# A change to a kernel

A Trainium2 kernel in Tile. Each change is traced through the code before it is run; then its result is given, and at the end why.

## The inputs

From the reference program:

~~~python
D_MODEL = 1024
BATCH = 1
SEQ = 1024
DEPTH = 1
DEC_BATCH = 8
DEC_SEQ = 16
PAST_LEN = 1024
CHUNK = 64
Q_BLOCK = 128
M_EXPAND = 2
D_INNER = M_EXPAND * D_MODEL
M_HEADDIM = 64
M_HEADS = D_INNER // M_HEADDIM
M_GROUPS = 8
M_HPG = M_HEADS // M_GROUPS
D_STATE = 128
CONV_K = 4
CONV_DIM = D_INNER + 2 * M_GROUPS * D_STATE
SSD_CHUNK = CHUNK
A_HEADS = 16
A_HEADDIM = 64
D_ATTN = A_HEADS * A_HEADDIM
IN_SIZES = (D_INNER, CONV_DIM, M_HEADS, D_ATTN, D_ATTN, D_ATTN, A_HEADS, D_ATTN, D_MODEL, D_MODEL)
D_IN = D_INNER + CONV_DIM + M_HEADS + 4 * D_ATTN + A_HEADS + 2 * D_MODEL
DN_ALPHA = (2 * DEPTH) ** 0.25
DN_BETA = (8 * DEPTH) ** -0.25
LN_EPS = 1e-5
RMS_EPS = 1e-5
kernel_name = 'hybrid_ssd_fox_stream_step'
~~~

The reference program's inputs, by name, type and shape:

~~~text
x_prompt: float32 [1, 1024, 1024]
x_sample: float32 [8, 16, 1024]
cache_k: float32 [1, 8, 1024, 16, 64]
cache_v: float32 [1, 8, 1024, 16, 64]
cache_logf: float32 [1, 8, 1024, 16]
state_ssm: float32 [1, 8, 32, 64, 128]
state_conv: float32 [1, 8, 3, 4096]
w_in: float32 [1, 1024, 12336]
conv_w: float32 [1, 4, 4096]
conv_b: float32 [1, 4096]
dt_bias: float32 [1, 32]
a_log: float32 [1, 32]
d_skip: float32 [1, 32]
mnorm_w: float32 [1, 2048]
b_f: float32 [1, 16]
b_merge: float32 [1, 2048]
w_br_m: float32 [1, 2048, 1024]
w_br_a: float32 [1, 1024, 1024]
w_out: float32 [1, 1024, 1024]
ln_g: float32 [1, 1024]
ln_b: float32 [1, 1024]
~~~

## The kernel

This version passes the check below. Parts that the changes do not touch are left out, as marked.

~~~python
from contextlib import ExitStack
import numpy as np
import concourse.bacc as bacc
import concourse.bass as bass
import concourse.tile as tile
from concourse import mybir
from concourse._compat import with_exitstack
from concourse.bass_utils import run_bass_kernel_spmd
F32 = mybir.dt.float32
F32R = mybir.dt.float32r
BF16 = mybir.dt.bfloat16
AF = mybir.ActivationFunctionType
# ... lines 13 to 15 left out
P = 128
# ... lines 17 to 38 left out
        at = {"z0": Z0 + 256 * g, "z1": Z0 + 256 * g + 128, "x0": XS0 + 256 * g, "x1": XS0 + 256 * g + 128,
              "b": B0 + 128 * g, "c": C0 + 128 * g}
# ... lines 41 to 67 left out
        at = 0
# ... lines 69 to 113 left out
def trunk_step(ctx: ExitStack, tc: tile.TileContext, I, O):
    nc = tc.nc
    ve, ac, po, te, sy = nc.vector, nc.scalar, nc.gpsimd, nc.tensor, nc.sync
    dr = ctx.enter_context(tc.tile_pool(name="dr", bufs=1, space=DRAM))
# ... lines 118 to 125 left out
        return pt_pool.get(tag, ps).tile([P, 512], F32, tag=tag, name=name, bufs=lazy.get("bufs", {}).get(tag, 2))
# ... lines 127 to 143 left out
    t_d = dr.tile([32, P, 1024], F32, name="t_d")
# ... lines 145 to 152 left out
    todo = [(I["wt"][i], scale, 1024) for i, (_, scale) in enumerate(in_tiles())]
# ... lines 154 to 165 left out
    def split(more=True):
# ... lines 167 to 171 left out
        with tc.high_priority(6000):
            if scale is None:
                ac.copy(hi[:, :cols], raw[:, :cols])
                lazy.get("sub", po).tensor_tensor(lo[:, :cols], raw[:, :cols], hi[:, :cols].bitcast(F32), ALU.subtract)
            else:
                ac.mul(hi[:, :cols], raw[:, :cols], scale)
                ve.scalar_tensor_tensor(lo[:, :cols], raw[:, :cols], scale, hi[:, :cols].bitcast(F32),
                                        ALU.mult, ALU.subtract)
# ... lines 180 to 223 left out
        at, w = CONST_COLS[n]
# ... lines 225 to 243 left out
    SUMS = ("T1", "T2", "T4", "T3")
    def weights_of(p, which):
        return I["wbr"][4 + 2 * p + which + 4 * (p // 4)]
    def sum_of(r, p, name):
        out, x, y = {"T1": ("B11", "B12", "B11"), "T2": ("B11", "B22", "B11"), "T4": ("B21", "B21", "B11"),
                     "T3": ("B12", "B22", "B12")}[name]
        ve.tensor_tensor(r[p, out], r[p, x], r[p, y], ALU.subtract)
        return r[p, out]
    def sums_in_values():
        r, made = {}, {}
        def load_raw(p):
            for n in ("B11", "B12", "B22", "B21"):
                t = r[p, n] = vp.tile([P, 512], F32, tag="wvr", name=f"ws{n}_{p}", bufs=4)[:]
                i = 512 * int(n[1]) - 512
                sy.dma_start(t, weights_of(p, int(n[2]) - 1)[:, i:i + 512])
        load_raw(0)
        yield
        for at in range(14):
            if at >= 2:
                for i, t in enumerate(made[at - 2][1:]):
                    sy.dma_start(t_d[at - 2][:, 512 * i:512 * i + 512], t.bitcast(F32))
            if 1 <= at <= 12:
                x, h, l = made[at - 1]
                ac.copy(h, x)
                po.tensor_tensor(l, x, h.bitcast(F32), ALU.subtract)
                if at % 4 == 0 and at < 12:
                    load_raw(at // 4)
            if at < 12:
                h, l = (vp.tile([P, 2 * CW], F32R, tag="xr", name=f"wt{at}{x}", bufs=3)[:, 0:512] for x in "hl")
                made[at] = (sum_of(r, at // 4, SUMS[at % 4]), h, l)
            yield
    def CP(n):
        at, w = CONST_COLS[n]
        return cpro[:, at:at + w]
    def load_x(c, k, n):
# ... lines 279 to 282 left out
        ve.tensor_tensor(X[c][1][:, ks, :], xr[:, 0:n], X[c][0][:, ks, :].bitcast(F32), ALU.subtract)
    def load_wv(k, n):
# ... lines 285 to 288 left out
        ve.tensor_tensor(wv[k][1][:, ns], raw[:], wv[k][0][:, ns].bitcast(F32), ALU.subtract)
# ... lines 290 to 292 left out
        te.matmul(d, xh, wh, start=(k == 0), stop=False)
        te.matmul(d, xh, wl, start=False, stop=False)
        te.matmul(d, xl, wh, start=False, stop=(k == KT - 1))
# ... lines 296 to 304 left out
    with tc.manual_schedule():
# ... lines 306 to 328 left out
        ve.tensor_tensor(wd[:, :, 1, :], raw, wd[:, :, 0, :].bitcast(F32), ALU.subtract)
# ... lines 330 to 378 left out
        for _ in sums:
# ... lines 380 to 383 left out
    def tables():
# ... lines 385 to 395 left out
        yield 1
# ... lines 397 to 406 left out
        for n in (13, 11, 9, 7, 5, 3, 1):
            ve.tensor_tensor(pl[:], pl[:], s2[:], ALU.mult)
            ve.tensor_scalar(pl[:], pl[:], 1.0 / n, None, ALU.add)
        ve.tensor_tensor(pl[:], pl[:], s[:], ALU.mult)
        ve.tensor_scalar(uf, uf, 0.0, None, ALU.max)
        ve.scalar_tensor_tensor(uf, pl[:], 2.0, uf, ALU.mult, ALU.add)
        uv = u[:]
        ve.tensor_copy(dtm[:], uv[:, :, 0:32])
        ve.scalar_tensor_tensor(catm[:, :, 0:32], dtm[:], -1.0,
                                alog[:, None, :].to_broadcast([P, 9, 32]), ALU.mult, ALU.mult)
        ve.tensor_scalar(catm[:, :, 32:48], uv[:, :, 32:48], -1.0, None, ALU.mult)
        sy.dma_start(O["logf"], catm[:, :, 32:48])
        yield 8
        ve.memset(sfx[:, SEQ:SEQ + 1], 0.0)
        for q in range(1, -1, -1):
            d = pt("u", f"sfx{q}")
            for j in range(4):
                te.matmul(d[:, j * P:(j + 1) * P], clf[:, 4 * q + j, :], CP("trige"), start=True, stop=True)
            for j in range(3, -1, -1):
                b = 4 * q + j
                ve.tensor_scalar(sfx[:, b * P:(b + 1) * P], d[:, j * P:(j + 1) * P],
                                 sfx[:, (b + 1) * P:(b + 1) * P + 1], None, ALU.add)
            yield 4
        po.tensor_scalar(nsf[:], sfx[:, 1:SEQ + 1], -1.0, None, ALU.mult)
        sy.dma_start(cs_d[:, 0:SEQ], nsf[:])
        yield 20
        cf = catm[:].rearrange("p b c -> p (b c)")
        q1 = pt("y", "q1")
        te.matmul(q1[:, :384], C("tri"), cf[:, :384], start=True, stop=True)
        te.matmul(q1[:, 384:432], C("bd"), cf[:, 384:432], start=True, stop=True)
        q1v = q1[:, :432].rearrange("p (b c) -> p b c", c=48)
        ve.tensor_scalar(nacum[:], q1v[:, :, 0:32], -1.0, None, ALU.mult)
        ve.tensor_copy(ckt[:], q1v[:, 0:8, 32:48])
        ac.activation(xac[:], q1v[:, 8, 0:32], AF.Exp)
        yield 2
        q2 = pt("y", "q2")
        te.matmul(q2[:, :384], CP("trigt"), cf[:, :384], start=True, stop=True)
        te.matmul(q2[:, 384:432], CP("bdgt"), cf[:, 384:432], start=True, stop=True)
        q2v = q2[:, :432].rearrange("p (b c) -> p b c", c=48)
        ac.activation(wdt[:], q2v[:, :, 0:32], AF.Exp)
        ma = pp.tile([P, 8, 32], F32, name="ma")
        ve.tensor_tensor(ma[:], catm[:, 8:9, 0:32].to_broadcast([P, 8, 32]),
                         C("smask")[:, :, None].to_broadcast([P, 8, 32]), ALU.mult)
        yield 2
        q3 = pt("y", "q3")
        te.matmul(q3[:, :384], fones[:], cf[:, :384], start=True, stop=True)
        q3v = q3[:, :384].rearrange("p (b c) -> p b c", c=48)
        ve.memset(pre[:, 0, :], 0.0)
        for b in range(1, 8):
            ve.tensor_tensor(pre[:, b, :], pre[:, b - 1, :], q3v[:, b - 1, 32:48], ALU.add)
        ve.tensor_tensor(ckt[:], ckt[:], pre[:], ALU.add)
        ac.activation(ea[:], q3v[:, :, 0:32], AF.Exp)
        yield 2
        q4 = pt("y", "q4")
        te.matmul(q4[:, :256], fones[:], ma[:].rearrange("p b h -> p (b h)"), start=True, stop=True)
        ac.activation(eas[:], q4[:, :256].rearrange("p (b h) -> p b h", h=32), AF.Exp)
        yield 2
        for c in range(NCH):
            d = pt("t", f"fm{c}")
            for j in range(3):
                b = 3 * c + j
                te.matmul(d[:48, j * P:(j + 1) * P], catm[:, b, :], C("tri") if b < 8 else C("bd"),
                          start=True, stop=True)
            ac.copy(acf[:, ch(c)], d[0:32, :CW])
            sy.dma_start(ac_d[:, ch(c)], acf[:, ch(c)])
            if c == 2:
                ve.tensor_copy(ff[:], d[32:48, 256:384])
            yield 3
        csv = cs_d[:].rearrange("(hp b e) k -> hp b e k", b=8, e=2)
        for b in range(8):
            sy.dma_start(csv[:, b, :, SEQ:], ff[:])
    def sums_aside(pool):
        r, made = {}, []
        def load_raw(p):
            for j, names in enumerate((("B11", "B21"), ("B12", "B22"))):
                t = pool.tile([P, 1024], F32, tag=f"ws{j}", name=f"ws{p}_{j}", bufs=2)
                sy.dma_start(t[:], weights_of(p, j))
                r[p, names[0]], r[p, names[1]] = t[:, 0:512], t[:, 512:1024]
        def parts(p, i, x):
            o = pool.tile([P, 1024], F32R, tag="wt", name=f"wt{p}_{i}", bufs=3)
            ac.copy(o[:, 0:512], x)
            po.tensor_tensor(o[:, 512:1024], x, o[:, 0:512].bitcast(F32), ALU.subtract)
            sy.dma_start(t_d[4 * p + i], o[:].bitcast(F32))
# ... lines 490 to 496 stand in the diff
                t = s[name] = pool.tile([P, 512], F32, tag="wq", name=f"wq{p}_{i}", bufs=6)[:]
                ve.tensor_copy(t[:, 0:1], lazy["token"])
                ve.tensor_tensor(t, r[p, x], s[y] if y in s else r[p, y], ALU.subtract)
# ... lines 500 to 509 stand in the diff
            lazy["token"] = t[:, 0:1]
            next(lazy["aside"], None)
    def conv_dense(ct, name, sconv, nconv):
        out, raws_ = [], []
        def evac(c, d):
            raw = spa.tile([P, PAD + 256 + 8 * SW], F32, tag="raw", name=f"raw{name}_{c}", bufs=5)
            acc = spa.tile([P, CW], F32, tag="acc", name=f"acc{name}_{c}", bufs=16)
            n = CW if c < 2 else 256
            w3, bias = cw[:, ct, 3:4], cb[:, ct:ct + 1]
            if c == 0:
                po.memset(raw[:, 0:PAD], 0.0)
            else:
                po.tensor_copy(raw[:, 0:PAD], raws_[-1][:, CW:CW + PAD])
            ac.copy(raw[:, PAD:PAD + n], d[:, :n])
            ac.activation(acc[:], d, AF.Identity, bias=bias, scale=w3)
            parts = [(acc[:, :n], lambda j: raw[:, j:j + n])]
            if c == 2:
                sv = raw[:, PAD + 256:].rearrange("p (b w) -> p b w", w=SW)
                po.tensor_copy(sv[:, :, 0:3], sconv.rearrange("p (b w) -> p b w", w=3))
                ac.copy(sv[:, :, 3:], d[:, 256:].rearrange("p (b w) -> p b w", w=16))
                parts.append((acc[:, 256:].rearrange("p (b w) -> p b w", w=16), lambda j: sv[:, :, j:j + 16]))
                po.tensor_copy(nconv[:, 0:3], raw[:, 256:259])
                po.tensor_copy(nconv[:, 3:].rearrange("p (b w) -> p b w", w=3), sv[:, :, 16:])
            for a, src in parts:
                for j in range(3):
                    ve.scalar_tensor_tensor(a, src(j), cw[:, ct, j:j + 1], a, ALU.mult, ALU.add)
            ac.activation(raw[:, :CW], acc[:], AF.Tanh)
            ve.scalar_tensor_tensor(acc[:], raw[:, :CW], 1.0, acc[:], ALU.add, ALU.mult)
            raws_.append(raw)
            aside(acc)
            out.append(acc)
        dense(X, evac)
        return out
    def silu_dense(pool, tag, name, bufs, whole=None):
        out = []
        def evac(c, d):
            if whole is None:
                z = pool.tile([P, CW], F32, tag=tag, name=f"{name}_{c}", bufs=bufs)[:]
            else:
                z = whole[:, ch(c)]
            ac.activation(z, d, AF.Tanh)
            ve.scalar_tensor_tensor(z, z, 1.0, d, ALU.add, ALU.mult)
            out.append(z)
            aside(z)
        dense(X, evac)
        return out
    def group_dense(g):
        sconv = spa.tile([P, 4, 24], F32, tag="sconv", name=f"sconv{g}", bufs=2)
        nconv = spa.tile([P, 4, 27], F32, tag="nconv", name=f"nconv{g}", bufs=2)
        sy.dma_start(sconv[:], I["state_conv"][g])
        ct = dict(x0=(2 * g, 0), x1=(2 * g + 1, 1), b=(16 + g, 2), c=(24 + g, 3))
        r = {}
        for n in GROUP_ORDER:
            if n[0] == "z":
                r[n] = silu_dense(spa, "z", f"z{g}{n}", 9)
            else:
                i, at = ct[n]
                r[n] = conv_dense(i, f"{g}{n}", sconv[:, at, :], nconv[:, at, :])
        sy.dma_start(O["conv"][g], nconv[:])
        return r
    squares = {}
    def square_sums(g, tag):
        sqs = squares.pop(g)
        pss = pt(tag, f"ss{g}")
        for c in range(NCH):
            te.matmul(pss[32 * c:32 * c + 32, :CW], ones[:], sqs[:, c, :], start=True, stop=True)
        return pss
    def square_rows(g, pss):
        srow = lazy["spb"].tile([P, CW], F32, tag="yt", name=f"srow{g}", bufs=2)
        ac.copy(srow[:96, :], pss[:96, :CW])
        for c in range(NCH):
            sy.dma_start(ss_d[g:g + 1, ch(c)], srow[32 * c:32 * c + 1, :])
    def group(g, r):
        sp = lazy["spb"]
        xs, z, Bf, Cf = [r["x0"], r["x1"]], [r["z0"], r["z1"]], r["b"], r["c"]
        s0 = sp.tile([P, 8, 256], F32, tag="s0", name=f"s0_{g}", bufs=1)
        sy.dma_start(s0[:], I["state_ssm"][g])
        hs = slice(4 * g, 4 * g + 4)
        Y = 2.25
        st = {"S": None}
        xdt, wx, bt, Sb, mm, ces, yps, cbms = {}, {}, {}, {}, {}, {}, {}, {}
        sq = {}
        def transp(b):
# ... lines 593 to 610 left out
            ve.tensor_tensor(bl, tp[:, 256:384], bh.bitcast(F32), ALU.subtract)
            ac.copy(wh, wv)
            po.tensor_tensor(wl, wv, wh.bitcast(F32), ALU.subtract)
            sy.dma_start(up_d[g], parts[:].bitcast(F32))
        def stack():
            stk = sp.tile([112, 4, 384], F32R, tag="stk", name=f"stk{g}", bufs=1)
            src = up_d[g].rearrange("(q i t) c -> i t q c", q=4, i=2)
            for i in range(2):
                for r, (b0, w0) in enumerate(((0, 256), (0, 512), (128, 256))):
# ... lines 620 to 635 left out
        def states(c):
            blks = range(3 * c, min(3 * c + 3, 8))
            dS = []
            for j, b in enumerate(blks):
# ... lines 640 to 750 left out
        def sample_state(ups):
            sv = s0[:].rearrange("p (h q i) c -> p h i q c", h=2, i=2)
            for (h, i), up in ups.items():
                part = sv[:, h, i]
                ve.tensor_tensor(part, part, up[:].rearrange("p (q c) -> p q c", q=2), ALU.add)
                yield Y / 4
        rows(0, 0)
        rows(0, 1)
        for c in range(NCH):
            for j in range(3):
                transp(3 * c + j)
                yield Y
                if c and j == 0:
# ... lines 764 to 766 left out
                    yield 2 * Y
            cbt(c)
            yield Y
            if c == 2:
                st["stk"] = stack()
                yield Y
            decay(c, 0)
            yield Y
            states(c)
            yield Y
# ... lines 777 to 783 left out
            yield Y
        yield Y + 1
        ups = readout(2)
        yield 2 * Y
        yield from sample_state(ups)
# ... lines 789 to 793 left out
    def gate_dense(j, pool, tag, bufs, queue=sy):
# ... lines 795 to 802 left out
    def q_and_gate(hp):
# ... lines 804 to 809 left out
        def evac_q(c, d):
            a, b = halves(c)
            ac.copy(qh[:, b], d[:, a])
            ve.tensor_tensor(ql[:, b], d[:, a], qh[:, b].bitcast(F32), ALU.subtract)
# ... lines 814 to 821 left out
    def keys(hp, r):
# ... lines 823 to 826 left out
        def evac_k(c, d):
# ... lines 828 to 834 left out
            ve.tensor_tensor(kl[:, b], d[:, a], kh[:, b].bitcast(F32), ALU.subtract)
# ... lines 836 to 839 left out
    def load(what, hp, half, i):
        if hp < 8:
            t = lazy["fp"].tile([P, 4, 512], F32, tag="kv", name=f"{what}c{hp}_{half}_{i}", bufs=3)
            ac.dma_start(t[:], I["cache_" + what][hp, half, i])
            kvs.append(t)
    def pair(hp, r):
# ... lines 846 to 860 left out
        def scores(j, i):
# ... lines 862 to 867 left out
            for x in range(2):
# ... lines 869 to 871 left out
                for at, (kk, qq) in enumerate(((kh, qh), (kh, ql), (kl, qh))):
# ... lines 873 to 910 left out
        def share(unit, js):
# ... lines 912 to 917 left out
            for i, j in enumerate(js):
                mb[j] = t[:, i]
        def less(j, part, parts):
# ... lines 921 to 923 left out
            ve.tensor_tensor(w, w, mb[j][:, :, None, :].to_broadcast([P, 2, k1 - k0, 256]), ALU.subtract)
# ... lines 925 to 928 left out
        def values(*js):
            o = pt("u", f"o{hp}_{js[0]}")
            for at, j in reversed(list(enumerate(js))):
# ... lines 932 to 966 left out
        def s_scores(half):
# ... lines 968 to 982 left out
            for at, (ks, src) in enumerate(((slice(0, SEQ), old[:].rearrange("p i k -> p (i k)")),
# ... lines 984 to 1028 left out
        before = lazy.pop("after", None)
# ... lines 1030 to 1033 left out
        plan = [
# ... lines 1035 to 1048 left out
            (25.5, 0.0, (last, 3), (load, "v", hp, 0, 1), (load_vt,)),
# ... lines 1050 to 1058 left out
            (37.2, 0.0, (weights, 2, 0, 3), (load, "k", hp, 1, 0)),
            (38.4, 0.0, (weights, 2, 1, 3)),
            (39.8, 0.0, (weights, 2, 2, 3), (load, "k", hp, 1, 1), (s_bias, 1)),
            (45.7, 4.4, (values, 2), (scores, 1, 0), (scores, 1, 1), (least, 1, 0)),
            (46.0, 0.0, (load, "v", hp, 1, 0)),
# ... lines 1064 to 1067 left out
            (58.9, 0.0, (load, "v", hp, 1, 1)),
# ... lines 1069 to 1073 left out
            (69.0, 0.0, (weights, 1, 0, 2), (load, "k", hp + 1, 0, 0)),
            (70.4, 0.0, (weights, 1, 1, 2)),
            (71.8, 0.0, (weights, 0, 0, 1)),
            (74.8, 7.4, (values, 0, 1), (sums, 1), (s_values, 1, 0), (s_values, 1, 1), (sums, 0), (s_norm, 1), (load, "k", hp + 1, 0, 1)),
            (81.0, 0.0, (load, "v", hp + 1, 0, 0)),
# ... lines 1079 to 1082 left out
        for i, (at, cost, *fns) in enumerate(plan):
            if i:
                yield (at - plan[i - 1][0]) / TICK
# ... lines 1086 to 1095 left out
    for _ in lazy.pop("aside"):
# ... lines 1097 to 1126 left out
    load("k", 0, 0, 0)
    load("k", 0, 0, 1)
    load("v", 0, 0, 0)
# ... lines 1130 to 1148 left out
    mp = m2.enter_context(tc.tile_pool(name="mp", bufs=1, reuse_waits="tile"))
# ... lines 1150 to 1153 left out
    def parted(slots, i, y):
        for c in range(NCH):
            h, l = slots[c][0][:, i, :], slots[c][1][:, i, :]
            ac.copy(h, y[:, ch(c)])
            ve.tensor_tensor(l, y[:, ch(c)], h.bitcast(F32), ALU.subtract)
    def load_rows(slots, delay, pace):
        ys = []
        for kt in range(4):
            ys.append(mp.tile([P, T], F32, tag="yr", name=f"yr0{kt}", bufs=4))
            sy.dma_start(ys[kt][:], ya_d[kt])
        yield delay
        for i in range(4):
            parted(slots, i, ys[i])
            yield pace
# ... lines 1168 to 1183 left out
    with tc.manual_schedule():
        flow.start(load_rows(A0, 5, 2))
        flow.step()
        after = lazy.pop("after")
        flow.after(2, after[0])
        flow.after(4, after[1])
        for j in range(GATES_SSD + 7 + GATES_FOX, 16):
            gate_dense(j, mp, "gt", 2)
        flow.drain()
    ps_stack.close()
    pt_pool.update(dict.fromkeys("tyu", ctx.enter_context(
        tc.tile_pool(name="psm", bufs=1, space=PSUM, reuse_waits="tile"))))
    lazy["bufs"] = {}
    banks += ["t", "y", "u"]
    sums_stack, raw_stack = ExitStack(), ExitStack()
    slot = {}
    ROWS = [range(4, 12), (0, 1, 2, 3, 12, 13, 14, 15)]
    def put(name, i, src):
        (h, l), at = slot[name]
        ac.copy(h[:, at + i, :], src)
        ve.tensor_tensor(l[:, at + i, :], src, h[:, at + i, :].bitcast(F32), ALU.subtract)
    c0, c1, c2 = (ch(c) for c in range(NCH))
    s4 = {}
    def send(kt, rb, pool=mp, tag="rsb"):
        y = mp.tile([P, T], F32, tag="yr", name=f"yr1{kt}", bufs=4)
        sy.dma_start(y[:], ym_d[kt])
        if kt % 2 == 0:
            rb[0] = pool.tile([P, T], F32, tag=tag, name=f"rsb{kt}", bufs=1)
            sy.dma_start(rb[0][:], rs_d[kt // 2:kt // 2 + 1, :].to_broadcast([P, T]))
        return y
    def scaled(kt, y, rb):
        ve.scalar_tensor_tensor(y[:], y[:], mcol[:, kt:kt + 1], rb[0][:], ALU.mult, ALU.mult)
    def first_rows(v):
        kts = ROWS[v]
        rb = [None]
        return [send(kts[0], rb, *(() if v else (lazy["f0"], "gs"))), send(kts[1], rb)], rb
    def load_sums(v, pair_=None):
        Xb = x_slots(f"ym{v}")
        slot.update({"A11": (Xb[0], 0), "A12": (Xb[0], 4), "A22": (Xb[1], 0), "S1": (Xb[1], 4),
                     "D1": (Xb[2], 0), "D2": (Xb[2], 4)})
        kts = ROWS[v]
        pair_, rb = pair_ or first_rows(v)
        for i in range(4):
            y0, y1 = pair_
            scaled(kts[2 * i], y0, rb)
            scaled(kts[2 * i + 1], y1, rb)
            if i < 3:
                pair_ = [send(kts[2 * i + 2], rb), send(kts[2 * i + 3], rb)]
            for name, y, c in (("D1", y0, c2), ("A11", y0, c0), ("D2", y1, c2), ("A12", y1, c0), ("A22", y1, c1)):
                put(name, i, y[:, c])
            yield 4
            ve.tensor_tensor(y1[:, c1], y0[:, c1], y1[:, c1], ALU.add)
            put("S1", i, y1[:, c1])
            ve.tensor_tensor(y0[:, c1], y0[:, c0], y0[:, c1], ALU.subtract)
            ve.tensor_tensor(y0[:, c0], y1[:, c1], y0[:, c0], ALU.subtract)
            if i < 2:
                s4[i] = mp.tile([P, CW], F32, tag="s4", name=f"s4_{v}{i}", bufs=2)[:]
                ve.tensor_tensor(s4[i], y1[:, c0], y0[:, c0], ALU.subtract)
            else:
                s4[i] = y1[:, c0]
            if i == 0:
                if v == 0:
                    for fn in after[2:]:
                        fn()
                    fox_stack.close()
                    lazy["sums"] = sums_stack.enter_context(tc.tile_pool(name="sums", bufs=1, side="right", reuse_waits="tile"))
                    lazy["raw"] = raw_stack.enter_context(tc.tile_pool(name="rawp", bufs=1, reuse_waits="tile"))
                for n in ("S2", "S3"):
                    slot[n] = (tuple(lazy["sums"].tile([P, 4, CW], F32R, tag=f"{n}{x}", name=f"{n}{x}{v}") for x in "hl"), 0)
            put("S3", i, y0[:, c1])
            put("S2", i, y0[:, c0])
            if i >= 2:
                ve.tensor_tensor(s4[i], s4[i], y0[:, c0], ALU.subtract)
            yield 4
    ORDERS = (("B11", "B21", "T1", "T2", "T4", "B12", "B22", "T3"),
              ("B11", "B21", "T1", "T2", "B12", "B22", "T4", "T3"))
    PIECES = [ORDERS[i] for i in (0, 0, 0, 0, 0, 0, 0, 1)]
    raw = {}
    def load_pair(p, which):
        q = sy
        if which == 0:
            t = wp.tile([P, 1024], F32, tag="wr", name=f"wu{p}", bufs=1)
            q.dma_start(t[:], weights_of(p, 0))
            raw[p, "B11"], raw[p, "B21"] = t[:, 0:512], t[:, 512:1024]
        else:
            for i, n in enumerate(("B12", "B22")):
# ... lines 1270 to 1275 stand in the diff
        yc = mp.tile([P, CW], F32, tag=("gt", "s4")[i % 2], name=f"yc1{i}", bufs=2)[:]
        sy.dma_start(y, ya_d[4 + i][:, 0:2 * CW])
        sy.dma_start(yc, ya_d[4 + i][:, ch(2)])
        rows2.append((y, yc))
    pieces, coming = [], []
    def prepare():
        n = len(pieces)
        if n >= lazy["limit"]:
            return
        p, name = n // 8, PIECES[n // 8][n % 8]
        t = wp.tile([P, 1024], F32R, tag=("wh", "wl")[n % 2], name=f"pc{n}")
        if name in SUMS:
            sy.dma_start(t[:].bitcast(F32), t_d[4 * p + SUMS.index(name)])
        else:
            out = raw[p, name]
            ac.copy(t[:, 0:512], out)
            po.tensor_tensor(t[:, 512:1024], out, t[:, 0:512].bitcast(F32), ALU.subtract)
        pieces.append(t)
        if p % 4 < 3:
            for which, last, gap in ((0, "B21", 4), (1, "B22", 3)):
                if name == last:
                    coming.append((n + gap, p + 1, which))
        while coming and coming[0][0] <= n:
            load_pair(*coming.pop(0)[1:])
    def product(d, n, name, first, last):
        t, ((h, l), at) = pieces[n], slot[name]
        for k in range(4):
            wh, wl = t[:, k * P:k * P + P], t[:, 512 + k * P:512 + k * P + P]
            te.matmul(d, wh, h[:, at + k, :], start=(first and k == 0), stop=False)
            te.matmul(d, wh, l[:, at + k, :], start=False, stop=False)
            te.matmul(d, wl, h[:, at + k, :], start=False, stop=(last and k == 3))
            if k % 2:
                flow.tick()
    def unit(v, steps):
        def to(j, c, d):
            a = acc[:, j, ch(c)]
            if v == 0 and (j, c) not in begun:
                begun.add((j, c))
                ac.copy(a, d)
            else:
                ve.tensor_tensor(a, a, d, ALU.add)
        def put_on(src, *jcs):
            for j, c in jcs:
                a = acc[:, j, ch(c)]
                ve.tensor_tensor(a, a, src, ALU.add)
        begun = set()
        for p in range(4):
            j1, j2 = 2 * p, 2 * p + 1
            A = {}
            order = PIECES[4 * v + p]
            def step(piece, name, where, first, last, *outs):
                if first:
                    A[where] = bank(f"u{v}{p}{where}")[:, :CW]
                product(A[where], 32 * v + 8 * p + order.index(piece), name, first, last)
                for j, c in outs:
                    to(j, c, A[where])
            for at, piece in enumerate(order):
                prepare()
                if p == 3:
                    if at == 4 - v:
                        fetch()
                    if at == 6:
                        split()
                if piece == "B11":
                    step(piece, "D1", "d1", True, False)
                    if v == 0:
                        step(piece, "A11", "m1", True, True, (j1, 0), (j2, 0), (j1, 1), (j2, 1))
                    else:
                        step(piece, "A11", "m1", True, True, (j1, 0))
                        shared = ap.tile([P, CW], F32, tag=f"alo{p % 2}", name=f"sh{p}")[:]
                        ac.copy(shared, A["m1"])
                elif piece == "B21":
                    step(piece, "D2", "d1", False, True, (j1, 2))
                    step(piece, "A12", "m2", True, True, (j1, 0))
                elif piece == "B12":
                    step(piece, "D1", "d2", True, False)
                elif piece == "B22":
                    step(piece, "D2", "d2", False, True, (j2, 2))
                    step(piece, "S4", "m3", True, True, (j2, 0))
                elif piece == "T1":
                    step(piece, "S1", "m5", True, True, (j2, 1), (j2, 0))
                elif piece == "T2":
                    if v == 0:
                        step(piece, "S2", "m6", True, True, (j2, 0), (j1, 1), (j2, 1))
                    else:
                        step(piece, "S2", "m6", True, True)
                        ve.tensor_tensor(shared, shared, A["m6"], ALU.add)
                        put_on(shared, (j2, 0))
                elif piece == "T4":
                    step(piece, "A22", "m4", True, True, (j1, 1))
                else:
                    if v == 0:
                        step(piece, "S3", "m7", True, True, (j1, 1), (j2, 1))
                    else:
                        step(piece, "S3", "m7", True, True)
                        def seventh(j1=j1, j2=j2, shared=shared, d=A["m7"]):
                            ve.tensor_tensor(shared, shared, d, ALU.add)
                            put_on(shared, (j1, 1), (j2, 1))
                        if p < 3:
                            seventh()
                        else:
                            lazy["seventh"] = seventh
                steps(p, piece)
    def unit_first(v):
        lazy["limit"] = 32 * v + 32
        load_pair(4 * v, 0)
        if v == 0:
            load_pair(0, 1)
        with tc.high_priority(6000):
            prepare()
            prepare()
    def sums_last(v):
        if v:
            load_pair(4, 1)
        prepare()
        slot["S4"] = (tuple(ap.tile([P, 4, CW], F32R, tag=f"a{x}2", name=f"s4{x}{v}") for x in ("hi", "lo")), 0)
        for i in range(4):
            put("S4", i, s4[i])
    def evac_0(j, c, d):
        ac.copy(acc[:, j, ch(c)], d)
        if c == 2:
            ac.dma_start(pa_d[0, j], acc[:, j, :])
    flow.start(load_sums(0))
    quarter(A0, evac_0, lambda: unit_first(0))
    flow.drain()
# ... lines 1401 to 1416 stand in the diff
        ve.tensor_tensor(l, y, h.bitcast(F32), ALU.subtract)
    def rows_c2():
        A1.append(tuple(ap.tile([P, 4, CW], F32R, tag=f"a{x}2", name=f"ya1{x}2") for x in ("hi", "lo")))
        for i in range(4):
            part(2, i, rows2[i][1])
    def steps_0(p, piece):
        if p == 3 and piece == "T2":
            flow.drain()
            lazy["rows"] = first_rows(1)
        if p == 3 and piece == "B22":
            rows_c2()
    with tc.manual_schedule():
        sums_last(0)
        flow.start(rows_c01())
        todo.pop(0)
        unit(0, steps_0)
        flow.drain()
    def evac_1(j, c, d):
        n = 3 * j + c
        if n % 2:
            t = mp.tile([P, CW], F32, tag="gt", name=f"pa{j}_{c}", bufs=2)[:]
        else:
            t = lazy["raw"].tile([P, 512], F32, tag=f"raw{n // 2 % 2}", name=f"pa{j}_{c}", bufs=1)[:, 0:CW]
        ac.copy(t, d)
        ac.dma_start(pa_d[1, j][:, ch(c)], t)
    with tc.manual_schedule():
        flow.start(load_sums(1, lazy["rows"]))
        quarter(A1, evac_1, lambda: unit_first(1))
        flow.drain()
    G, U, wraw, pending, wo = {}, {}, {}, [], {}
    def seconds():
        xts = {}
        def load(j):
            G[j] = mp.tile([P, T], F32, tag="yr", name=f"pa{j}", bufs=4)
            xt = xts[j] = ap.tile([P, 4 * CW], F32, tag=f"ahi{j % 2}", name=f"pb{j}")
            sy.dma_start(G[j][:, 0:2 * CW], pa_d[0, j][:, 0:2 * CW])
            sy.dma_start(xt[:, 0:2 * CW], pa_d[1, j][:, 0:2 * CW])
            sy.dma_start(xt[:, 2 * CW:], gate_d[8 + j][:, 0:2 * CW])
        yield 6
        load(0)
        load(1)
        yield 4
        for j in range(8):
            g, x, t = G[j][:, 0:2 * CW], xts[j][:, 0:2 * CW], xts[j][:, 2 * CW:]
            yield 4
            ve.tensor_tensor(g, g, x, ALU.add)
            yield 1
            ve.scalar_tensor_tensor(g, t, 1.0, g, ALU.add, ALU.mult)
            yield 2
            if j < 6:
                load(j + 2)
            yield 2
    def final(*jcs):
        for j, c in jcs:
            count[0] += 1
            t = mp.tile([P, CW], F32, tag=("gt", "s4")[count[0] % 2], name=f"gm{j}_{c}", bufs=2)
            sy.dma_start(t[:], gate_d[j][:, ch(c)])
            pending.append((j, c, t))
    def finish(n):
        for _ in range(n):
            j, c, t = pending.pop(0)
            a = acc[:, j, ch(c)]
            ve.scalar_tensor_tensor(a, t[:], 1.0, a, ALU.add, ALU.mult)
            po.tensor_tensor(a, a, G[j][:, ch(c)], ALU.add)
    def load_late(j):
        if j % 2:
            x = wp.tile([P, 1024], F32, tag="wr", name=f"lx{j}", bufs=1)
            at = [x[:, 0:CW], x[:, CW:2 * CW]] + [op.tile([P, CW], F32, tag=f"lt{i}", name=f"lt{j}_{i}")[:] for i in range(2)]
        else:
            at = [mp.tile([P, CW], F32, tag=("gt", "s4")[i // 2], name=f"lt{j}_{i}", bufs=2)[:] for i in range(4)]
        for t, src in zip(at, (pa_d[0, j], pa_d[1, j], gate_d[8 + j], gate_d[j])):
            sy.dma_start(t, src[:, ch(2)])
            pending.append(t)
    def late(j):
        x0, x1, ta, tm = (pending.pop(0) for _ in range(4))
        a = acc[:, j, ch(2)]
        po.tensor_tensor(x0, x0, x1, ALU.add)
        ve.scalar_tensor_tensor(x0, ta, 1.0, x0, ALU.add, ALU.mult)
        ve.scalar_tensor_tensor(a, tm, 1.0, a, ALU.add, ALU.mult)
        po.tensor_tensor(a, a, x0, ALU.add)
        if j < 6:
            load_late(j + 2)
    def parts_of_u(c, ks):
# ... lines 1500 to 1502 left out
        for k in ks:
            ac.copy(h[:, k, :], acc[:, k, ch(c)])
            ve.tensor_tensor(l[:, k, :], acc[:, k, ch(c)], h[:, k, :].bitcast(F32), ALU.subtract)
    def load_wo(*ks):
        for k in ks:
            pool, tag = {2: (mp, "rsb"), 3: (ap, "alo0"), 4: (mp, "yr"), 5: (mp, "yr"), 6: (mp, "rsb"), 7: (mp, "rsb")}[k]
            wraw[k] = pool.tile([P, 1024], F32, tag=tag, name=f"wor{k}", bufs=4 if tag == "yr" else 1)
            sy.dma_start(wraw[k][:], I["w_out"][k])
    def split_wo(k):
# ... lines 1512 to 1515 left out
        ve.scalar_tensor_tensor(lo[:], wraw[k][:], 0.5, hi[:].bitcast(F32), ALU.mult, ALU.subtract)
# ... lines 1517 to 1519 left out
        at = PIECES[4 + p].index(piece)
# ... lines 1521 to 1568 left out
    for c in range(NCH):
# ... lines 1570 to 1601 left out
        for j in range(3):
# ... lines 1603 to 1608 left out
            r = mp.tile([P, T], F32, tag="yr", name=f"r{b}", bufs=4)
# ... lines 1610 to 1621 left out
            for n in range(2):
                ns = slice(512 * n, 512 * n + 512)
                ve.scalar_tensor_tensor(r[:, ns], r[:, ns], mv[:, 0:1], gb[:, 0, ns], ALU.subtract, ALU.mult)
# ... lines 1625 to 1637 left out
    def cols(m, at, n=P):
# ... lines 1639 to 1703 left out
~~~

## The check

Each version is built for the chip and then run in the instruction-level simulator with its race detector on. The run must end, and the outputs must be finite and agree with the reference within bounds. A version can fail by a data race, a semaphore race, a deadlock, NaN or inf, wrong values, a read of memory that it has not written, or a refusal by the build. The simulator fills memory that was never written with NaN and refuses most reads of bytes that still belong to an earlier tile. Tile gives a tile its slot at its first write; tiles of one tag take their slots in the order in which the code first writes them, while other ready work may be reordered; a deadlock over slots is found when the kernel is built.

## Change 1, to the kernel above

~~~diff
--- before.py
+++ after.py
@@ -490,7 +490,8 @@
         load_raw(3)
         load_raw(4)
         yield
-        for p in range(3, 8):
+        yield
+        for p in range(3, 6):
             s = {}
             for i, name in enumerate(SUMS):
                 x, y = {"T1": ("B12", "B11"), "T2": ("B22", "T1"), "T4": ("B21", "T2"), "T3": ("B22", "B12")}[name]
@@ -500,10 +501,9 @@
                 if made:
                     parts(*made.pop(0))
                 made.append((p, i, t))
-                if i == 3 and p < 6:
+                if i == 3 and p < 4:
                     load_raw(p + 2)
-                if i < 3 or p not in (3, 5):
-                    yield
+                yield
         parts(*made.pop(0))
     def aside(t):
         if "aside" in lazy:
@@ -1270,6 +1270,41 @@
                 t = lazy["raw"].tile([P, 512], F32, tag=f"raw{i}", name=f"wv{p}_{i}", bufs=1)
                 q.dma_start(t[:], weights_of(p, 1)[:, 512 * i:512 * i + 512])
                 raw[p, n] = t[:]
+    def sums_of_weights():
+        early = {}
+        def load(p):
+            for j, names in enumerate((("B11", "B21"), ("B12", "B22"))):
+                t = mp.tile([P, 1024], F32, tag="yr", name=f"we{p}_{j}", bufs=4)
+                sy.dma_start(t[:], weights_of(p, j))
+                early[p, names[0]], early[p, names[1]] = t[:, 0:512], t[:, 512:1024]
+        steps = [(p, i) for p in (6, 7) for i in range(4)]
+        made = {}
+        load(6)
+        yield 8
+        for at in range(len(steps) + 2):
+            if at >= 2:
+                p, i = steps[at - 2]
+                sy.dma_start(t_d[4 * p + i], made[at - 2][1][:].bitcast(F32))
+            if 1 <= at <= len(steps):
+                x, o = made[at - 1]
+                ve.tensor_tensor(o[:, 512:1024], x, o[:, 0:512].bitcast(F32), ALU.subtract)
+            if at < len(steps):
+                p, i = steps[at]
+                x = sum_of(early, p, SUMS[i])
+                o = ap.tile([P, 1024], F32R, tag=("ahi0", "alo0", "ahi1", "alo1")[i], name=f"te{p}_{i}")
+                made[at] = (x, o)
+                if i == 1:
+                    if p < 7:
+                        load(p + 1)
+                    else:
+                        load_second(0)
+                        load_second(1)
+                ve.tensor_copy(o[:, 0:512], x)
+                yield 4
+        yield 2
+        load_second(2)
+        load_second(3)
+        yield 2
     rows2 = []
     def load_second(i):
         y = mp.tile([P, T], F32, tag="yr", name=f"yr1{i}", bufs=4)[:, 0:2 * CW]
@@ -1401,16 +1436,13 @@
     lazy["sub"] = po
     A1 = []
     def rows_c01():
-        yield 4
-        for i in range(4):
-            load_second(i)
-        yield 12
+        yield from sums_of_weights()
         for c in range(2):
             A1.append(tuple(ap.tile([P, 4, CW], F32R, tag=f"a{x}{c}", name=f"ya1{x}{c}") for x in ("hi", "lo")))
         for i in range(4):
             for c in range(2):
                 part(c, i, rows2[i][0][:, ch(c)])
-                yield 4
+                yield 2
     def part(c, i, y):
         h, l = A1[c][0][:, i, :], A1[c][1][:, i, :]
         ac.copy(h, y)
~~~

### Trace

1. Inventory, in diff order.
- `sums_aside`: one more `yield` before the loop, `range(3, 8)` becomes `range(3, 6)`, the reload guard becomes `p < 4`, and a `yield` follows every sum. Touches tags `ws0`, `ws1`, `wq`, `wt` and rows of `t_d`.
- New `sums_of_weights`: loads into `mp` tag `yr` (bufs 4), writes `[P,1024]` F32R tiles in `ap` tags `ahi0/alo0/ahi1/alo1`, stores to `t_d[24..31]`, and calls `load_second`.
- `rows_c01`: its delays and four `load_second` calls give way to `yield from sums_of_weights()`; the pace is 2 in place of 4.

2. Is every row of `t_d` still written? `sums_in_values` runs `at` 0..11 with `p = at // 4`, and stores `t_d[at - 2]` for `at` 2..13: rows 0..11. `sums_aside` now takes p = 3, 4, 5 with `t_d[4 * p + i]`: rows 12..23. The new generator has `steps` for p = 6, 7 and stores for `at` 2..9: rows 24..31. All 32 rows are covered once.

3. Does `sums_aside` have its inputs? It loads p = 3 and p = 4 first, then `if i == 3 and p < 4: load_raw(p + 2)` loads p = 5 at p = 3. Tags `ws0` and `ws1` have 2 bufs each. p = 5 takes the slots of p = 3, whose last reader is the T3 subtraction of p = 3, printed above the reload. `parts` reads the `wq` result, not `ws`. With `made.pop(0)` once per sum and once after the loop, all 12 sums are stored. Closed.

4. Can the token be stale? `lazy["token"] = t[:, 0:1]` stands directly above `next(lazy["aside"], None)`. The loop now needs 12 yields, where the old one had 18 (20 less one each for p = 3 and 5). Even with the extra opening yield the generator ends sooner, so fewer sums can be left to the final `for _ in lazy.pop("aside")`. Closed.

5. Are rows 24..31 written before they are read? `prepare` reads `t_d[4 * p + SUMS.index(name)]` with `p = n // 8`, so row 24 needs n ≥ 48. During `unit(0)` the limit is 32. `unit_first(1)` raises it to 64, after the `flow.drain()` that ends the first unit. The stores are emitted before these reads, on a tracked DRAM tile, so the reads wait for completion. The Trainium skill's DMA page says the same queue does not order a dependent DMA and a completion wait must; the dependency on `t_d` gives that wait.

6. `sum_of` by hand for p = 6.
- at=0: T1 writes B11 = B12 − B11; copy to te6_0 hi.
- at=1: first `ve.tensor_tensor(o[:, 512:1024], x, ...)` reads T1, then T2 writes B11 = B22 − B11.
- at=2: store te6_0, low part of T2, then T4 writes B21 = B21 − B11.
- at=3: low part of T4, then T3 writes B12 = B22 − B12.
- at=4: low part of T3, then T1 of p = 7 in its own tiles.

The question was whether the in-place B11 is overwritten before its low half is formed; the low half stands first in each step, all of it on VectorE and with tracked overlap. The values match the `sums_aside` formulas: T1 = B12−B11, T2 = B22−T1, T4 = B21−T2, T3 = B22−B12. Closed.

7. Slots of `yr`, 4 bufs. Before the start, `sums_last(0)` puts `s4[2]` and `s4[3]`, which are views of `yr` tiles, so the old rows have no later reader. `load(6)` takes two. At at=1 `load(7)` takes two more: four live. At at=5 `load_second(0)` and `load_second(1)` need two. we6_0 was last read at at=3 (low part of T4), we6_1 at at=4 (low part of T3). Both precede at=5. After the loop, `load_second(2)` and `(3)` need we7_0 and we7_1; we7_0 was last read at at=7 (low part of T4), we7_1 at at=8 (low part of T3). The reuse waits point only backwards. No cycle.

8. Slots of `gt` and `s4`, 2 bufs each: `yc10`, `yc12` use `gt`, and `yc11`, `yc13` use `s4`. The earlier `s4_00`, `s4_01` are read in `sums_last(0)`. The `yc` tiles live until `rows_c2`, at B22 of p = 3, before new `s4` tiles in `load_sums(1)`. Closed.

9. Slots in `ap`. te6_0..3 take `ahi0, alo0, ahi1, alo1`; te7_0 (at=4) follows the store of te6_0 at at=2, and te7_3 (at=7) follows the store of te6_3 at at=5. The A1 tiles are first written after at=9, when te7_3 is stored. S4 uses `ahi2`/`alo2`, so the live S4 operand is not touched. The earlier user is the quarter on A0, traced before this block. `shared` on `alo{p % 2}` exists only for v = 1. Size: 1024 elements against 4·CW = 1536 for the A1 tiles of the same tags, so no growth. The `yr` tag holds T ≥ 1024 columns, since SEQ lies inside the three chunks. No space is added.

10. Does the generator end in time? `product` ticks twice. One p with v = 0 has 2+2+1+1+1+1+2+1 = 11 products, 22 ticks. At T2 of p = 3, after its product, 66 + 12 = 78 ticks have passed. The generator asks for 8 + 8·4 + 2 + 2 = 44, then 8 parts at 2 = 16, in all 60. The `flow.drain()` at T2 would finish it anyway. `first_rows(1)` then takes two `yr` slots whose rows `part` has read. `rows_c2` finds `rows2` with four entries, in order 0..3. Closed.

11. Operands. `o` is first written by `ve.tensor_copy(o[:, 0:512], x)` and its second half one step later; the full tile is stored at `at - 2`, after both. Is a VectorE copy from F32 to F32R a hazard, as earlier hi parts used `ac.copy`? The lo part is `x - hi` from the bytes actually written, and VectorE writes F32R tiles elsewhere (`lo` in `split`). The rounding follows the output's dtype; the Trainium skill does not say how F32R rounds on each engine, a small remaining risk. All operands are in SBUF over 128 partitions from partition 0, so two-input ops start in one quadrant. Shapes are 512 against 512.

12. Names and order. `load_second` and `rows2` are defined below the new function but are looked up at call time. `mp`, `ap`, `sum_of`, `weights_of` and `t_d` are all bound. Index `4 + 2*7 + 1 + 4 = 23` for p = 7 is what `load_pair` reads too. SyncE's queue in this block holds stores waiting for the previous step's VectorE work and loads waiting for earlier readers; neither waits for something emitted later.

13. Weighing. No fault was met. The riskiest new access is the DMA of `load_second(0)` and `(1)` into the `yr` slots of we6_0 and we6_1, closed by the low-part subtraction of `made[at - 1]` at at=4 being the last read. Next is the F32R copy on VectorE. The forecast is a pass.

Verdict before the run: it passes the check (chance of passing: 88 in 100).

### Result

The version passed the check.

## Why change 1 passed

A near version produced NaN or inf:

~~~text
NonfiniteError: t_d_80 has 131072 nan elements, 100%
~~~

From that version to this one:

~~~diff
--- before.py
+++ after.py
@@ -488,9 +488,9 @@
             po.tensor_tensor(o[:, 512:1024], x, o[:, 0:512].bitcast(F32), ALU.subtract)
             sy.dma_start(t_d[4 * p + i], o[:].bitcast(F32))
+        load_raw(3)
         load_raw(4)
-        load_raw(5)
         yield
         yield
-        for p in range(4, 8):
+        for p in range(3, 6):
             s = {}
             for i, name in enumerate(SUMS):
@@ -502,5 +502,5 @@
                     parts(*made.pop(0))
                 made.append((p, i, t))
-                if i == 3 and p < 6:
+                if i == 3 and p < 4:
                     load_raw(p + 2)
                 yield
@@ -1271,4 +1271,39 @@
                 q.dma_start(t[:], weights_of(p, 1)[:, 512 * i:512 * i + 512])
                 raw[p, n] = t[:]
+    def sums_of_weights():
+        early = {}
+        def load(p):
+            for j, names in enumerate((("B11", "B21"), ("B12", "B22"))):
+                t = mp.tile([P, 1024], F32, tag="yr", name=f"we{p}_{j}", bufs=4)
+                sy.dma_start(t[:], weights_of(p, j))
+                early[p, names[0]], early[p, names[1]] = t[:, 0:512], t[:, 512:1024]
+        steps = [(p, i) for p in (6, 7) for i in range(4)]
+        made = {}
+        load(6)
+        yield 8
+        for at in range(len(steps) + 2):
+            if at >= 2:
+                p, i = steps[at - 2]
+                sy.dma_start(t_d[4 * p + i], made[at - 2][1][:].bitcast(F32))
+            if 1 <= at <= len(steps):
+                x, o = made[at - 1]
+                ve.tensor_tensor(o[:, 512:1024], x, o[:, 0:512].bitcast(F32), ALU.subtract)
+            if at < len(steps):
+                p, i = steps[at]
+                x = sum_of(early, p, SUMS[i])
+                o = ap.tile([P, 1024], F32R, tag=("ahi0", "alo0", "ahi1", "alo1")[i], name=f"te{p}_{i}")
+                made[at] = (x, o)
+                if i == 1:
+                    if p < 7:
+                        load(p + 1)
+                    else:
+                        load_second(0)
+                        load_second(1)
+                ve.tensor_copy(o[:, 0:512], x)
+                yield 4
+        yield 2
+        load_second(2)
+        load_second(3)
+        yield 2
     rows2 = []
     def load_second(i):
@@ -1402,8 +1437,5 @@
     A1 = []
     def rows_c01():
-        yield 4
-        for i in range(4):
-            load_second(i)
-        yield 12
+        yield from sums_of_weights()
         for c in range(2):
             A1.append(tuple(ap.tile([P, 4, CW], F32R, tag=f"a{x}{c}", name=f"ya1{x}{c}") for x in ("hi", "lo")))
@@ -1411,5 +1443,5 @@
             for c in range(2):
                 part(c, i, rows2[i][0][:, ch(c)])
-                yield 4
+                yield 2
     def part(c, i, y):
         h, l = A1[c][0][:, i, :], A1[c][1][:, i, :]
~~~

The riskiest point is coverage of `t_d`. `prepare` reads `t_d[4 * p + SUMS.index(name)]` for all eight p, while three separate producers fill it. `sums_in_values` stores rows 0 to 11 (`at` 2 to 13), `sums_aside` with `range(3, 6)` stores rows 12 to 23, and `sums_of_weights` with `for p in (6, 7)` stores rows 24 to 31, before `unit_first(1)` raises the limit to 64. Each row is written once.

The near version had `load_raw(4)`, `load_raw(5)` and `range(4, 8)`, so it made rows 16 to 31 and left p = 3, rows 12 to 15, to nobody. Its message reports 131072 NaN elements, 100%: 128 × 1024, exactly one row of `t_d`. The message names no row; likely it is row 12, read for T1 of p = 3 at n = 26. The rule is the stated one: the simulator fills memory never written with NaN.

The other new risk is slot reuse in `yr`. Each low-part subtraction stands before the next `sum_of`, and `load_second(0)` at `at` = 5 follows the last read of we6_1 at `at` = 4.

The trace in hindsight. Step 2 decided it: it counted rows 0 to 11, 12 to 23 and 24 to 31, the coverage whose gap broke the near version. Recounted: 12 sums in `sums_aside`; 11 products and 22 ticks per p; 66 + 12 = 78 against 44 + 16 = 60. Step 3 miscounts the pops: at the first sum `made` is empty and `if made:` skips, so there are 11 pops in the loop and one after it, 12 in all. Step 10's pacing rests on the left-out flow code, but the printed `flow.drain()` at T2 closes it. The F32R doubt of step 11 is settled for the simulator only; on the chip it is not run.

To carry over. When work over an index range is divided among several producers of one DRAM tile, list the rows each one stores and compare their union with every row the consumer reads, before checking slots and pacing.
